# A change to a kernel

A Trainium2 kernel in Tile for eight cores. Each change is traced through the code before it is run; then its result is given, and at the end why.

## The inputs

From the reference program:

~~~python
D_MODEL = 1024
BATCH = 1
SEQ = 256
DEPTH = 2
PLE_DIM = 256
FOX_HEADS = 8
FOX_HEAD_DIM = 64
FOX_WIDTH = FOX_HEADS * FOX_HEAD_DIM
Q_BLOCK = 128
POOL_WINDOWS = (2, 4, 8, 16)
POOL_GROUPS = 4
POOL_GROUP_DIM = 128
POOL_WIDTH = POOL_GROUPS * POOL_GROUP_DIM
GDN_HEADS = 4
GDN_HEAD_DIM = 128
GDN_WIDTH = GDN_HEADS * GDN_HEAD_DIM
GDN_CONV = 4
GDN_CHUNK = 64
N_BRANCHES = 3
IN_SPLITS = (3 * FOX_WIDTH, FOX_HEADS, POOL_WIDTH, 3 * GDN_WIDTH, GDN_HEADS, GDN_HEADS, GDN_WIDTH, N_BRANCHES * D_MODEL)
IN_WIDTH = sum(IN_SPLITS)
PEER_HEADS = 8
PEER_KEYS = 128
PEER_N_EXPERTS = PEER_KEYS * PEER_KEYS
PEER_QUERY_DIM = 256
PEER_HALF = PEER_QUERY_DIM // 2
PEER_TOPK = 16
PEER_TOKEN_BLOCK = 128
DEEPNORM_ALPHA = (2 * DEPTH) ** 0.25
DEEPNORM_BETA = (8 * DEPTH) ** -0.25
LN_EPS = 1e-5
RMS_EPS = 1e-6
L2_EPS = 1e-6
kernel_name = "hybrid_fox_pool_gdn_peer_deepnorm"
~~~

The reference program's inputs, by name, type and shape, before any split over the cores:

~~~text
x: bfloat16 [1, 256, 1024]
p: bfloat16 [2, 1, 256, 256]
w_in: bfloat16 [2, 1024, 7184]
fox_fb: bfloat16 [2, 8]
pool_w: bfloat16 [2, 4, 128, 128]
pool_scale: bfloat16 [2, 512]
gdn_conv: bfloat16 [2, 4, 1, 1536]
gdn_a_log: bfloat16 [2, 4]
gdn_dt_bias: bfloat16 [2, 4]
gdn_norm: bfloat16 [2, 128]
w_branch: bfloat16 [2, 3, 512, 1024]
w_out: bfloat16 [2, 1024, 1024]
ln1_g: bfloat16 [2, 1024]
ln1_b: bfloat16 [2, 1024]
peer_wq: bfloat16 [2, 1024, 2048]
peer_k1: bfloat16 [2, 8, 128, 128]
peer_k2: bfloat16 [2, 8, 128, 128]
peer_u: bfloat16 [2, 16384, 1024]
peer_v: bfloat16 [2, 16384, 1024]
ple_gate: bfloat16 [2, 1024, 1024]
ple_proj: bfloat16 [2, 256, 1024]
ln2_g: bfloat16 [2, 1024]
ln2_b: bfloat16 [2, 1024]
~~~

## The kernel

This version passes the check below. Parts that the changes do not touch are left out, as marked.

~~~python
from contextlib import ExitStack
import ml_dtypes
import numpy as np
import concourse.bass as bass
from concourse import mybir
BF = mybir.dt.bfloat16
F32 = mybir.dt.float32
U32 = mybir.dt.uint32
A = mybir.AluOpType
AF = mybir.ActivationFunctionType
AXX = mybir.AxisListType.X
ALL = ("core_a", "core_b", "hbm")
PAIR = ("core_a", "core_b")
GROUPS = [list(range(8))]
NL = 2
ALPHA = 4 ** 0.25
NEG = -1e30
def input_shard_spec():
    return {
        "fox_fb": (None, ALL),
        "pool_w": (None, PAIR, None, "hbm"),
        "pool_scale": (None, ALL),
# ... lines 23 to 50 left out
        same = (p // (2 * b)) == (f // (2 * b))
# ... lines 52 to 57 left out
        src, dst = t[:, None], t[None, :]
# ... lines 59 to 66 left out
def kernel(tc, ins, outs):
    nc = tc.nc
    V, S, G, T, SP = nc.vector, nc.scalar, nc.gpsimd, nc.tensor, nc.sync
# ... lines 70 to 74 left out
    with ExitStack() as es:
        cst = es.enter_context(tc.sbuf_pool(name="cst", bufs=1))
        wp = es.enter_context(tc.sbuf_pool(name="wp", bufs=1))
# ... lines 78 to 86 left out
        def sb(shape, dt, name, pool=None, **k):
            return (pool or ap_).tile(shape, dt, name=name, tag=k.pop("tag", name), **k)
        def ps(shape, dt=F32, tag="p"):
            return psum[tag].tile(shape, dt, name="ps_" + tag, tag=tag)
        def exchange(dst, src, **pat):
            with tc.collective(replica_groups=GROUPS, shared_outs=[dst], sems=1) as cc:
                (recv,) = cc.sems
                inc = cc.remote_dma_broadcast_einops(dst, src, remote_sem=recv, **pat)
                cc.wait_inc(recv, inc, acquire=[dst])
        bulk = []
        gate = []
        def load(dst, src, pace=4):
            ins_ = SP.dma_start(out=dst, in_=src)
            ins_ = getattr(ins_, "ins", ins_)
            info = mybir.DependencyInfo(mybir.DependencyClass.Sync, mybir.DependencyReason.DATA)
            if gate:
                tc.add_manual_dep(ins_, gate[-1].name, info, reason="start of a bulk load")
            if len(bulk) >= pace:
                tc.add_manual_dep(ins_, bulk[-pace].name, info, reason="pace of bulk loads")
            bulk.append(ins_)
# ... lines 107 to 109 left out
        def preload(func):
            S.activation(junk[:], zero1[:], func)
        def warm(n):
            p = ps([128, 512], tag="t")
            for _ in range(n):
                T.matmul(p[:], lhsT=wz[:, 0:128], rhs=wz[:], start=True, stop=True)
        AG = dict(repeat="R p f -> S p R f")
# ... lines 117 to 123 left out
        S.dma_start(out=mats[:, 0:4, :], in_=mats_d[:, 0:4, :])
# ... lines 125 to 128 left out
        prowb = sb([12, 128], BF, "prowb", cst)
        G.memset(prowb[:], 0.0)
        w_in = ins["w_in"]
        def load_w_in(l):
            def cols(dst, c0, n):
                load(dst, w_in[l, :, bass.ds(c0, n)].rearrange("(k p) c -> p k c", p=128), 2 if l else 6)
            wfba = sb([128, 8, 3], BF, f"wfba{l}", wp)
# ... lines 136 to 143 left out
            if l == 0:
                cv = ins["gdn_conv"]
                def cvrow(dst, c0, n):
                    SP.dma_start(out=dst, in_=cv[:, :, 0, bass.ds(c0, n)].rearrange("l j c -> (l j) c"))
                cvrow(prow[0:8, :], h * 128 + 512, 128)
                cvrow(prow[8:16, :], h * 128, 128)
                cvrow(prow[16:24, 0:64], pid * 64 + 1024, 64)
                cvrow(prow[16:24, 64:128], h * 128 - (pid % 2) * 64 + 1088, 64)
                for i, n in enumerate(("fox_fb", "gdn_a_log", "gdn_dt_bias")):
                    S.dma_start(out=prs[:, i, :], in_=ins[n][:, 0:1].rearrange("l o -> o l").partition_broadcast(128))
            cols(wg[:, :, 128:256], h * 128 + 2056, 128)
            cols(wg[:, :, 256:320], pid * 64 + 3080, 64)
            cols(wg[:, :, 320:384], h * 256 - pid * 64 + 3144, 64)
            if l == 0:
                S.dma_start(out=mats[:, 4:11, :], in_=mats_d[:, 4:11, :])
            for i in range(3):
                cols(wf[:, :, i * 64 : i * 64 + 64], pid * 64 + 512 * i, 64)
            cols(wg[:, :, 384:448], pid * 64 + 3600, 64)
            cols(wpl[:], h * 128 + 1544, 128)
            for i in range(3):
                cols(wgt[:, :, i * 128 : i * 128 + 128], pid * 128 + 4112 + 1024 * i, 128)
            return wfba, wg, wf, wpl, wgt
        w0 = load_w_in(0)
        xo = sb([128, 2, 128], BF, "xo")
        SP.dma_start(out=xo[:], in_=ins["x"][0, :, bass.ds(pid * 128, 128)].rearrange("(b p) c -> p b c", p=128))
        band = sb([128, 2, 256], BF, "band", cst)
        SP.dma_start(out=band[:], in_=band_d[bass.ds((pid // 2) * 256, 256), :].rearrange("(b p) c -> p b c", p=128))
        icnt = sb([128, 256], F32, "icnt", cst)
        SP.dma_start(out=icnt[64:128, :], in_=icnt_d[bass.ds((pid // 2) * 64, 64), :])
        lnr = sb([128, NL, 4, 128], BF, "lnr", tag="e2")
        for i, n in enumerate(("ln1_g", "ln1_b", "ln2_g", "ln2_b")):
            SP.dma_start(out=prowb[2 * i : 2 * i + 2, :], in_=ins[n][:, :])
        SP.dma_start(out=prowb[8:10, 0:64], in_=ins["gdn_norm"][:, :])
        SP.dma_start(out=prowb[10:12, 64:128], in_=ins["pool_scale"][:, :])
        for i, n in enumerate(("ln1_g", "ln1_b", "ln2_g", "ln2_b")):
            SP.dma_start(out=lnr[:, :, i, :], in_=ins[n][:, :].partition_broadcast(128))
        onesb = sb([128, 1], BF, "onesb", cst)
        V.memset(onesb[:], 1.0)
        ones = sb([128, 128], BF, "ones", cst)
        V.memset(ones[:], 1.0)
        wz = sb([128, 512], BF, "wz", cst)
        V.memset(wz[:], 0.0)
        identf = sb([128, 128], F32, "identf", cst)
        V.tensor_copy(identf[:], ident)
        nhalf = sb([128, 2], F32, "nhalf", cst)
        G.memset(nhalf[:], -0.5)
# ... lines 190 to 209 left out
        def make_diag(l, eng):
            dg = sb([128, 12, 128], BF, "dg")
            eng.tensor_tensor(
                dg[:].rearrange("p (c j) f -> p c j f", c=3),
                ident.unsqueeze(1).unsqueeze(1).to_broadcast([128, 3, 4, 128]),
                prm[:].rearrange("p (c l j) -> p l c j", c=3, l=2)[:, l].unsqueeze(3).to_broadcast([128, 3, 4, 128]),
                op=A.mult,
            )
            return dg
# ... lines 219 to 221 left out
        G.iota(iorep[:], [[1, 128], [0, 16]], base=0, channel_multiplier=0, allow_small_or_imprecise_dtypes=True)
        lnf = sb([128, NL, 4, 128], F32, "lnf", cst)
        prmb = sb([128, 12], F32, "prmb", cst)
        zn = sb([128, NL], F32, "zn", cst)
        def late_setup():
            pprm = ps([128, 12], BF, "t")
            T.transpose(pprm[:], prowb[:], ident[0:12, 0:12])
            V.tensor_copy(prmb[:], pprm[:])
            V.tensor_scalar(zn[:], prmb[:, 8:10], 0.5, None, op0=A.mult)
            V.tensor_scalar(ah[:], xo[:], ALPHA, None, op0=A.mult)
            G.tensor_scalar(lnf[:, 0], lnr[:, 0], ALPHA, None, op0=A.mult)
            G.tensor_scalar(lnf[:, 1, 0:2], lnr[:, 1, 0:2], ALPHA, None, op0=A.mult)
            G.tensor_scalar(lnf[:, 1, 2:4], lnr[:, 1, 2:4], 1.0, None, op0=A.mult)
        def load_rest_a(l):
            w = {}
            w["wbA"] = sb([128, 8, 128], BF, f"wbA{l}", wp, tag="wbA")
            w["wbB"] = sb([64, 8, 128], BF, f"wbB{l}", wp, tag="wbB")
            wb = ins["w_branch"]
            for n in range(3):
                dst = w["wbB"][:] if n == 2 else w["wbA"][n * 64 : n * 64 + 64]
                load(dst, wb[l, n].rearrange("(r p) c -> p r c", p=64))
            w["wpw"] = sb([128, 64], BF, f"wpw{l}", wp, tag="wpw")
            load(w["wpw"][:], ins["pool_w"][l, 0])
            w["wo"] = sb([128, 8, 128], BF, f"wo{l}", wp, tag="wo")
            load(w["wo"][:], ins["w_out"][l].rearrange("(k p) c -> p k c", p=128))
            return w
        def load_rest_b(l, w):
            w["wq"] = sb([128, 8, 256], BF, f"wq{l}", wp, tag="wq")
            load(w["wq"][:], ins["peer_wq"][l].rearrange("(k p) c -> p k c", p=128))
            w["kk"] = sb([128, 2, 128], BF, f"kk{l}", wp, tag="kk")
            load(w["kk"][:, 0], ins["peer_k1"][l, 0])
            load(w["kk"][:, 1], ins["peer_k2"][l, 0])
            w["plg"] = sb([128, 8, 128], BF, f"plg{l}", wp, tag="plg")
            load(w["plg"][:], ins["ple_gate"][l].rearrange("(k p) c -> p k c", p=128))
            w["plp"] = sb([128, 2, 128], BF, f"plp{l}", wp, tag="plp")
            load(w["plp"][:], ins["ple_proj"][l].rearrange("(k p) c -> p k c", p=128))
            w["pin"] = sb([128, 2, 256], BF, f"pin{l}", wp, tag="pin")
            load(w["pin"][:], ins["p"][l, 0].rearrange("(b p) c -> p b c", p=128))
            return w
        def load_u(l):
            us = []
            for j in range(16):
                u = sb([128, 1024], BF, f"u{l}_{j}", sp_, tag="ustg")
                load(u[:], ins["peer_u"][l, j * 128 : (j + 1) * 128, :])
                us.append(u)
            return us
        def load_v(l):
            vs = []
            for j in range(16):
                v = sb([128, 1024], BF, f"v{l}_{j}", *((sp_,) if j < 6 else (vp,)), tag="ustg" if j < 6 else "v")
                load(v[:], ins["peer_v"][l, j * 128 : (j + 1) * 128, :])
                vs.append(v)
            return vs
        def small(name, n=2, dt=F32):
            return sb([128, n], dt, name)
        def mixer(l, hT, ah, wts, dg, rest):
            wfba, wg, wf, wpl, wgt = wts
            L = {"rest": rest, "us": us0}
            def proj(dst, w, c0, n, ks=range(8)):
                for k in ks:
                    T.matmul(dst, lhsT=w[:, k, c0 : c0 + n], rhs=hT[:, k, :], start=k == 0, stop=k == 7)
            def blk(b):
                return slice(b * 128, b * 128 + 128)
            def fill_gen():
# ... lines 286 to 300 left out
                thv = sb([128, 256], F32, "thv")
# ... lines 302 to 369 left out
                for n in range(3):
                    if n == 1:
# ... lines 372 to 381 left out
                        exchange(L["ag1"][:], pl1[:], **AG)
                        yield
                    pg = ps([128, 256])
                    proj(pg[:], wgt, n * 128, 128, range(4))
                    yield
                    proj(pg[:], wgt, n * 128, 128, range(4, 8))
                    S.activation(thg[:, n, :], pg[:], AF.Tanh, scale=0.5)
                    yield
                L["uts"] = []
                for j in range(16):
                    if j == 12:
                        L["prep"] = prep_peer(l, L["rest"])
                        yield
                    ut = sb([128, 8, 128], BF, f"ut{l}_{j}", up, tag="ut")
                    p = ps([128, 8, 128], BF, "t")
                    for k in range(8):
                        T.transpose(p[:, k, :], L["us"][j][:, k * 128 : (k + 1) * 128], ident)
                    (V.tensor_copy if j % 2 else S.copy)(ut[:], p[:])
                    L["uts"].append(ut)
                    yield
            fg = fill_gen()
            def fill(n):
                for _ in range(n):
                    if next(fg, "end") == "end":
                        break
            vT = sb([128, 256], BF, "vT")
            fqk = sb([64, 2, 256], BF, "fqk")
# ... lines 409 to 418 left out
            X = sb([128, 2, 2], F32, "spx")
# ... lines 420 to 435 left out
            V.tensor_tensor(ghl[:, 1], gsf[:], ghl[:, 0], op=A.subtract)
            def gcol(dst, kind, mat, b, start=False, stop=False):
                for i in range(2):
                    T.matmul(dst, lhsT=ghl[:, i, kind, b : b + 1].to_broadcast([128, 128]), rhs=mat, start=start and i == 0, stop=stop and i == 1)
# ... lines 440 to 451 left out
            def conv(i):
                pc = ps([128, 256], tag="g")
                for j in range(4):
                    T.matmul(pc[:], lhsT=dg[:, 4 * i + j, :], rhs=xp[:, i, j : j + 256], start=j == 0, stop=j == 3)
                th = sb([128, 256], F32, f"thk{i}")
                S.activation(th[:], pc[:], AF.Tanh, scale=0.5)
                V.scalar_tensor_tensor(kq[:, i, :], th[:], 1.0, pc[:], op0=A.add, op1=A.mult)
# ... lines 459 to 498 left out
            BT = sb([128, 7, 2, 128], BF, "BT", tag="d4")
# ... lines 500 to 568 left out
            on = sb([128, 2, 64], BF, "on")
            for b in range(2):
                V.tensor_scalar(on[:, b, :], po[:, b, 0:64], ft[:, b : b + 1], None, op0=A.mult)
            fill(5)
            pon = ps([64, 256], BF, "g")
            for b in range(2):
                T.transpose(pon[:, blk(b)], on[:, b, :], ident)
# ... lines 576 to 579 left out
            while "ag1" not in L:
                fill(1)
            def branch(w, a, lo, hi):
                p = ps([128, 256], tag="g")
                for R in range(8):
                    T.matmul(p[:], lhsT=w[lo:hi, R, :], rhs=a[lo:hi, R, :], start=R == 0, stop=R == 7)
                return p
            m0 = sb([128, 256], F32, "m0")
            m1 = sb([128, 256], F32, "m1")
            p = branch(rest["wbA"], L["ag1"], 0, 64)
            V.scalar_tensor_tensor(m0[:], thg[:, 0, :], 1.0, p[:], op0=A.add, op1=A.mult)
            p = branch(rest["wbA"], L["ag1"], 64, 128)
            V.scalar_tensor_tensor(m1[:], thg[:, 1, :], 1.0, p[:], op0=A.add, op1=A.mult)
            V.tensor_tensor(m0[:], m0[:], m1[:], op=A.add)
            fill(3)
            p = branch(rest["wbB"], ag2, 0, 64)
            m2 = sb([128, 256], F32, "m2", tag="thv")
            V.scalar_tensor_tensor(m2[:], thg[:, 2, :], 1.0, p[:], op0=A.add, op1=A.mult)
            mg = sb([128, 256], BF, "mg")
            V.tensor_tensor(mg[:], m0[:], m2[:], op=A.add)
            mT = sb([128, 8, 256], BF, "mT", tag="b4")
            exchange(mT[:], mg[:], **AG)
            fill(5)
            y = sb([128, 2, 128], F32, "y")
            for b in range(2):
# ... lines 605 to 609 left out
            return y, L
        def ln_core(l, which, y, bs, gap):
            n = len(bs)
            b0 = bs[0]
            st = sb([128, 2, 6], F32, f"lnst{b0}")
            for i, b in enumerate(bs):
                V.bn_stats(st[:, i, :], y[:, b, :])
            sta = sb([128, 8, 12], F32, f"lnsta{b0}")
            exchange(sta[:, :, 0 : 6 * n], st[:, 0:n].rearrange("p a b -> p (a b)"), **AG)
            gap()
            mv = sb([128, 2, 2], F32, f"lnmv{b0}")
            for i in range(n):
                V.bn_aggr(mv[:, i, :], sta[:, :, 6 * i : 6 * i + 6])
            rstd = small(f"lnrstd{b0}")
            V.tensor_scalar(rstd[:, 0:n], mv[:, 0:n, 1], 1e-5, None, op0=A.add)
            G.tensor_tensor(rstd[:, 0:n], rstd[:, 0:n], nhalf[:, 0:n], op=A.pow)
            xh = sb([128, 2, 128], F32, f"xh{b0}")
            for i, b in enumerate(bs):
                V.tensor_scalar(xh[:, i, :], y[:, b, :], mv[:, i, 0:1], rstd[:, i : i + 1], op0=A.subtract, op1=A.mult)
            return xh
        def ln_rows(l, which, n):
            return [lnf[:, l, 2 * which + i, :].unsqueeze(1).to_broadcast([128, n, 128]) for i in range(2)]
        def ln_T(l, which, xh, n):
            p = ps([128, 2, 128], tag="g")
            for i in range(n):
                T.transpose(p[:, i, :], xh[:, i, :], identf[:])
            c = which * 4 + l
            return p[:, 0:n].rearrange("p a b -> p (a b)"), prmb[:, c : c + 1], prmb[:, c + 2 : c + 3]
        def ln1(l, y, fill):
            xh = ln_core(l, 0, y, (0, 1), lambda: fill(5))
            hi = sb([128, 256], BF, "ho")
            hx = sb([128, 256], F32, "hx", tag="zg")
            lo = sb([128, 256], BF, "hl", tag="pl1")
            p, g, b = ln_T(l, 0, xh, 2)
            S.activation(hi[:, 0:128], p[:, 0:128], AF.Identity, scale=g, bias=b)
            V.tensor_scalar(hi[:, 128:256], p[:, 128:256], g, b, op0=A.mult, op1=A.add)
            S.activation(hx[:, 0:128], p[:, 0:128], AF.Identity, scale=g, bias=b)
            V.tensor_scalar(hx[:, 128:256], p[:, 128:256], g, b, op0=A.mult, op1=A.add)
            V.tensor_tensor(lo[:], hx[:], hi[:], op=A.subtract)
            hT = sb([128, 8, 256], BF, "hT", tag="hT1")
            hL = sb([128, 8, 256], BF, "hL", tag="a4")
            with tc.collective(replica_groups=GROUPS, shared_outs=[hT[:], hL[:]], sems=2) as cc:
                r1, r2 = cc.sems
                i1 = cc.remote_dma_broadcast_einops(hT[:], hi[:], remote_sem=r1, **AG)
                i2 = cc.remote_dma_broadcast_einops(hL[:], lo[:], remote_sem=r2, **AG)
                cc.wait_inc(r1, i1, acquire=[hT[:]])
                cc.wait_inc(r2, i2, acquire=[hL[:]])
            fill(30)
            warm(4)
            ah = sb([128, 2, 128], F32, "ah", tag="ah1")
            rows = ln_rows(l, 0, 2)
            G.tensor_tensor(ah[:], xh[:], rows[0], op=A.mult)
            G.tensor_tensor(ah[:], ah[:], rows[1], op=A.add)
            return hT, ah, hL
        def ln2_block(l, y, b, last, hT, ah):
            xh = ln_core(l, 1, y, (b,), lambda: None)
            yield
            rows = ln_rows(l, 1, 1)
            if last:
                hf = sb([128, 128], F32, f"hf32{b}")
                V.tensor_tensor(hf[:], xh[:, 0], lnf[:, l, 2, :], op=A.mult)
                hb = sb([128, 128], BF, f"hb{b}")
                V.tensor_tensor(hb[:], hf[:], lnf[:, l, 3, :], op=A.add)
                fin = sb([128, 8, 128], BF, f"fin{b}", tag=f"fr{b}")
                exchange(fin[:], hb[:], **AG)
                SP.dma_start(out=out[0, b * 128 : b * 128 + 128, :], in_=fin[:].rearrange("p r c -> p (r c)"))
                return
            p, g, bb = ln_T(l, 1, xh, 1)
            ho = sb([128, 128], BF, f"ho2{b}")
            S.activation(ho[:], p, AF.Identity, scale=g, bias=bb)
            exchange(hT[:, :, b * 128 : b * 128 + 128], ho[:], **AG)
            G.tensor_tensor(ah[:, b, :], xh[:, 0], lnf[:, l, 2, :], op=A.mult)
            G.tensor_tensor(ah[:, b, :], ah[:, b, :], lnf[:, l, 3, :], op=A.add)
        def prep_peer(l, rest):
            kT = sb([128, 2, 128], BF, "kT")
            p = ps([128, 2, 128], BF)
            for i in range(2):
                T.transpose(p[:, i, :], rest["kk"][:, i, :], ident)
            V.tensor_copy(kT[:], p[:])
            p = ps([128, 2, 256], BF)
            for b in range(2):
                for k in range(2):
                    T.transpose(p[:, k, b * 128 : b * 128 + 128], rest["pin"][:, b, k * 128 : k * 128 + 128], ident)
            pT = sb([128, 2, 256], BF, "pT", tag="fqk")
            V.tensor_copy(pT[:], p[:])
            pe = ps([128, 2, 128])
            for b in range(2):
                for k in range(2):
                    T.matmul(pe[:, b, :], lhsT=pT[:, k, b * 128 : b * 128 + 128], rhs=rest["plp"][:, k, :], start=k == 0, stop=k == 1)
            pj = sb([128, 2, 128], F32, "pj")
            V.tensor_scalar(pj[:], pe[:], 0.5, None, op0=A.mult)
            return kT, pj
        def peer(l, hT, hL, ah, L):
            rest, uts = L["rest"], L["uts"]
            kT, pj = L["prep"]
            preload(AF.Gelu)
            gact = sb([128, 16, 256], BF, "gact")
            def act(j0, j1):
                for jp in range(j0, j1):
                    p = ps([128, 2, 256])
                    for jj in range(2):
                        for k in range(8):
                            T.matmul(p[:, jj, :], lhsT=uts[2 * jp + jj][:, k, :], rhs=hT[:, k, :], start=k == 0, stop=k == 7)
                    S.activation(gact[:, 2 * jp : 2 * jp + 2, :], p[:], AF.Gelu)
# ... lines 714 to 727 left out
            for b in range(2):
                for i in range(2):
                    T.matmul(psc_[b][:, i, :], lhsT=qT[:, i, b * 128 : b * 128 + 128], rhs=kT[:, i, :], start=True, stop=False)
                    T.matmul(psc_[b][:, i, :], lhsT=qL[:, i, b * 128 : b * 128 + 128], rhs=kT[:, i, :], start=False, stop=True)
            d3s = {}
            def topk(b):
# ... lines 734 to 736 left out
                for i in range(2):
                    s_, v_, x_, t_ = psc_[b][:, i, :], vals[:, i, :], idx[:, i, :], tmp[:, i, :]
                    V.max(v_[:, 0:8], s_)
                    V.match_replace(t_, v_[:, 0:8], s_, NEG)
                    V.max(v_[:, 8:16], t_)
                cand = sb([128, 16, 16], F32, f"cand{b}", tag=("dec", "pr")[b])
                V.tensor_tensor(
                    cand[:],
                    vals[:, 0, :].unsqueeze(2).to_broadcast([128, 16, 16]),
                    vals[:, 1, :].unsqueeze(1).to_broadcast([128, 16, 16]),
                    op=A.add,
                )
                for i in range(2):
                    s_, v_, x_, t_ = psc_[b][:, i, :], vals[:, i, :], idx[:, i, :], tmp[:, i, :]
                    V.max_index(x_[:, 0:8], v_[:, 0:8], s_)
                    V.max_index(x_[:, 8:16], v_[:, 8:16], t_)
                xr = sb([128, 2, 16, 16], BF, f"xr{b}", tag="xr")
                S.copy(xr[:], idx[:].unsqueeze(3).to_broadcast([128, 2, 16, 16]))
                yield
                tv = sb([128, 16], F32, f"tv{b}")
                pos = sb([128, 16], U32, f"pos{b}")
                ctmp = sb([128, 256], F32, "ctmp", tag="thv")
                c_ = cand[:].rearrange("p a b -> p (a b)")
                V.max(tv[:, 0:8], c_)
                V.match_replace(ctmp[:], tv[:, 0:8], c_, NEG)
                V.max(tv[:, 8:16], ctmp[:])
                V.max_index(pos[:, 0:8], tv[:, 0:8], c_)
                V.max_index(pos[:, 8:16], tv[:, 8:16], ctmp[:])
                ntm = small(f"ntm{b}", 1)
                V.tensor_scalar(ntm[:], tv[:, 0:1], -1.0, None, op0=A.mult)
                wt = sb([128, 16], F32, f"wt{b}")
                wsum = small(f"wsum{b}", 1)
                G.tensor_scalar(ntm[:], ntm[:], 0.5, None, op0=A.mult)
                th = sb([128, 16], F32, f"wth{b}")
                S.activation(th[:], tv[:], AF.Tanh, bias=ntm[:], scale=0.5)
                yield
                G.tensor_scalar(wt[:], th[:], 1.0, None, op0=A.add)
                G.tensor_scalar(th[:], th[:], -1.0, 1.0, op0=A.mult, op1=A.add)
                kd = sb([128, 2, 16], U32, f"kd{b}")
                V.tensor_scalar(kd[:, 0, :], pos[:], 4, None, op0=A.logical_shift_right)
                V.tensor_scalar(kd[:, 1, :], pos[:], 15, None, op0=A.bitwise_and)
                kf = sb([128, 2, 16], BF, f"kf{b}")
                V.tensor_copy(kf[:], kd[:])
                eq = sb([128, 2, 16, 16], BF, f"eq{b}", tag="eq")
                V.tensor_tensor(
                    eq[:],
                    kf[:].unsqueeze(2).to_broadcast([128, 2, 16, 16]),
                    iorep[:, 0:16, :].unsqueeze(1).to_broadcast([128, 2, 16, 16]),
                    op=A.is_equal,
                )
                V.reciprocal(th[:], th[:])
                G.tensor_tensor(wt[:], wt[:], th[:], op=A.mult)
                V.tensor_tensor(eq[:], eq[:], xr[:], op=A.mult)
                R3 = sb([128, 3, 16], BF, f"R3{b}")
                n = 8
                while n > 1:
                    V.tensor_tensor(eq[:, :, 0:n, :], eq[:, :, 0:n, :], eq[:, :, n : 2 * n, :], op=A.add)
                    n //= 2
                V.tensor_tensor(R3[:, 0:2, :], eq[:, :, 0, :], eq[:, :, 1, :], op=A.add)
                V.tensor_reduce(wsum[:], wt[:], axis=AXX, op=A.add)
                V.reciprocal(wsum[:], wsum[:])
                V.tensor_scalar(R3[:, 2, :], wt[:], wsum[:], None, op0=A.mult)
                yield
                pr3 = ps([16, 3, 128], BF, "t")
                for f in range(3):
                    T.transpose(pr3[:, f, :], R3[:, f, :], ident)
                src3 = sb([16, 8, 3, 16], BF, f"src3{b}")
                V.tensor_copy(src3[:], pr3[:].rearrange("p f (s t) -> p s f t", s=8))
                d3 = sb([128, 3, 16], BF, f"d3{b}")
                exchange(d3[:].rearrange("p a b -> p (a b)"), src3[:].rearrange("p s f t -> p s (f t)"), rearrange="R j S f -> S (R j) f")
                d3s[b] = d3
            Wr, OO = {}, {}
            def onehots(b):
                def bc(f):
                    return d3s[b][:, f, :].unsqueeze(1).to_broadcast([128, 128, 16])
                O2 = sb([128, 128, 16], BF, "O2", tag="a4")
                V.tensor_tensor(O2[:], iorep[:], bc(1), op=A.is_equal)
                O1 = sb([128, 128, 16], BF, "O1", tag="b4")
                V.tensor_tensor(O1[:], iorep[:], bc(0), op=A.is_equal)
                V.tensor_tensor(O1[:], O1[:], bc(2), op=A.mult)
                OO[b] = O2, O1
            def build_w(b):
                O2, O1 = OO[b]
                Ws = sb([128, 8, 16, 16], BF, f"Ws{b}", tag=("d4", "Ws1")[b])
                for q in range(4):
                    p = ps([128, 4, 128], tag="g")
                    for t in range(4):
                        T.matmul(p[:, t, :], lhsT=O2[:, :, 4 * q + t], rhs=O1[:, :, 4 * q + t], start=True, stop=True)
                    dst = Ws[:].rearrange("p s i t -> p t (s i)")[:, 4 * q : 4 * q + 4, :]
                    (S.copy if q % 2 else V.tensor_copy)(dst, p[:])
                wr = sb([128, 8, 256], BF, f"Wr{b}", tag=("c4", "Wr1")[b])
                exchange(wr[:], Ws[:].rearrange("p s i t -> p s (i t)"), **A2A)
                Wr[b] = wr
            def gate_mul(b):
                gb = gact[:, :, b * 128 : b * 128 + 128].rearrange("p j (r t) -> p j r t", t=16)
                wb = Wr[b][:].rearrange("p r (j t) -> p j r t", t=16)
                for q in range(4):
                    V.tensor_tensor(gb[:, 4 * q : 4 * q + 4], gb[:, 4 * q : 4 * q + 4], wb[:, 4 * q : 4 * q + 4], op=A.mult)
            base = sb([128, 2, 128], F32, "base", tag="thz")
            def ple():
                ppg = ps([128, 2, 128])
                for b in range(2):
                    for k in range(8):
                        T.matmul(ppg[:, b, :], lhsT=hT[:, k, b * 128 : b * 128 + 128], rhs=rest["plg"][:, k, :], start=k == 0, stop=k == 7)
                thp = sb([128, 2, 128], F32, "thp", tag="kqs")
                S.activation(thp[:], ppg[:], AF.Tanh, scale=0.5)
                G.tensor_tensor(base[:], thp[:], pj[:], op=A.mult)
                G.tensor_tensor(base[:], base[:], pj[:], op=A.add)
                G.tensor_tensor(base[:], base[:], ah[:], op=A.add)
            def step(g):
                next(g, None)
            tk = [topk(0), topk(1)]
            act(1, 2)
            step(tk[0])
            act(2, 3)
            step(tk[0])
            act(3, 4)
            step(tk[0])
            step(tk[0])
            act(4, 5)
            step(tk[1])
            onehots(0)
            act(5, 7)
            build_w(0)
            step(tk[1])
            act(7, 8)
            step(tk[1])
            ple()
            step(tk[1])
            gate_mul(0)
            y = sb([128, 2, 128], F32, "y2", tag="y")
            frs = []
            nhT = nah = None
            if l < NL - 1:
                nhT = sb([128, 8, 256], BF, "hT", tag="hT0")
                nah = sb([128, 2, 128], F32, "ah", tag="ah0")
            def finish(b):
                p = ps([128, 128], tag="g")
                for R in range(8):
                    T.matmul(p[:], lhsT=ident, rhs=frs[b][:, R, :], start=R == 0, stop=R == 7)
                V.tensor_tensor(y[:, b, :], base[:, b, :], p[:], op=A.add)
                yield from ln2_block(l, y, b, l == NL - 1, nhT, nah)
            fin0 = finish(0)
            for b in range(2):
                fo = sb([128, 8, 128], BF, f"fo{b}", tag=("thg", "e2")[b])
                pv = [ps([128, 512]) for _ in range(2)]
                for j in range(16):
                    if b == 0 and j == 2:
                        onehots(1)
                    if b == 0 and j == 12:
                        build_w(1)
                    if b and j == 6:
                        next(fin0, None)
                    if b and j == 13:
                        next(fin0, None)
                    for hf in range(2):
                        T.matmul(pv[hf][:], lhsT=gact[:, j, b * 128 : b * 128 + 128], rhs=vs[j][:, hf * 512 : hf * 512 + 512], start=j == 0, stop=j == 15)
                for hf in range(2):
                    (S.copy if hf else V.tensor_copy)(fo[:].rearrange("p s c -> p (s c)")[:, hf * 512 : hf * 512 + 512], pv[hf][:])
                fr = sb([128, 8, 128], BF, f"fr{b}")
                exchange(fr[:], fo[:], **A2A)
                frs.append(fr)
                if b == 0:
                    gate_mul(1)
            warm(8)
            for _ in finish(1):
                warm(6)
            if l < NL - 1:
                warm(8)
            return nhT, nah, nxt
        rest0 = load_rest_a(0)
        us0 = load_u(0)
        load_rest_b(0, rest0)
        with tc.manual_schedule(engines={mybir.EngineType.PE, mybir.EngineType.DVE, mybir.EngineType.Activation}):
            nxt = (w0, dg, rest0)
            for l in range(NL):
                y, L = mixer(l, hT, ah, *nxt)
                hT, ah, hL = ln1(l, y, L["fill"])
                hT, ah, nxt = peer(l, hT, hL, ah, L)
~~~

## The check

Each version is built for the chip and then run in the instruction-level simulator with its race detector on. The run must end, and the outputs must be finite and agree with the reference within bounds. A version can fail by a data race, a semaphore race, a deadlock, NaN or inf, wrong values, a read of memory that it has not written, or a refusal by the build. The simulator fills memory that was never written with NaN and refuses most reads of bytes that still belong to an earlier tile. Tile gives a tile its slot at its first write; tiles of one tag take their slots in the order in which the code first writes them, while other ready work may be reordered; a deadlock over slots is found when the kernel is built.

## Change 1, to the kernel above

~~~diff
--- before.py
+++ after.py
@@ -156,6 +156,10 @@
             cols(wg[:, :, 320:384], h * 256 - pid * 64 + 3144, 64)
             if l == 0:
                 S.dma_start(out=mats[:, 4:11, :], in_=mats_d[:, 4:11, :])
+                for i, n in enumerate(("ln1_g", "ln1_b", "ln2_g", "ln2_b")):
+                    SP.dma_start(out=prowb[2 * i : 2 * i + 2, :], in_=ins[n][:, :])
+                SP.dma_start(out=prowb[8:10, 0:64], in_=ins["gdn_norm"][:, :])
+                SP.dma_start(out=prowb[10:12, 64:128], in_=ins["pool_scale"][:, :])
             for i in range(3):
                 cols(wf[:, :, i * 64 : i * 64 + 64], pid * 64 + 512 * i, 64)
             cols(wg[:, :, 384:448], pid * 64 + 3600, 64)
@@ -170,13 +174,7 @@
         SP.dma_start(out=band[:], in_=band_d[bass.ds((pid // 2) * 256, 256), :].rearrange("(b p) c -> p b c", p=128))
         icnt = sb([128, 256], F32, "icnt", cst)
         SP.dma_start(out=icnt[64:128, :], in_=icnt_d[bass.ds((pid // 2) * 64, 64), :])
-        lnr = sb([128, NL, 4, 128], BF, "lnr", tag="e2")
-        for i, n in enumerate(("ln1_g", "ln1_b", "ln2_g", "ln2_b")):
-            SP.dma_start(out=prowb[2 * i : 2 * i + 2, :], in_=ins[n][:, :])
-        SP.dma_start(out=prowb[8:10, 0:64], in_=ins["gdn_norm"][:, :])
-        SP.dma_start(out=prowb[10:12, 64:128], in_=ins["pool_scale"][:, :])
-        for i, n in enumerate(("ln1_g", "ln1_b", "ln2_g", "ln2_b")):
-            SP.dma_start(out=lnr[:, :, i, :], in_=ins[n][:, :].partition_broadcast(128))
+        lnr = sb([128, NL, 4, 128], BF, "lnr", tag="Wr1")
         onesb = sb([128, 1], BF, "onesb", cst)
         V.memset(onesb[:], 1.0)
         ones = sb([128, 128], BF, "ones", cst)
@@ -229,9 +227,6 @@
             V.tensor_copy(prmb[:], pprm[:])
             V.tensor_scalar(zn[:], prmb[:, 8:10], 0.5, None, op0=A.mult)
             V.tensor_scalar(ah[:], xo[:], ALPHA, None, op0=A.mult)
-            G.tensor_scalar(lnf[:, 0], lnr[:, 0], ALPHA, None, op0=A.mult)
-            G.tensor_scalar(lnf[:, 1, 0:2], lnr[:, 1, 0:2], ALPHA, None, op0=A.mult)
-            G.tensor_scalar(lnf[:, 1, 2:4], lnr[:, 1, 2:4], 1.0, None, op0=A.mult)
         def load_rest_a(l):
             w = {}
             w["wbA"] = sb([128, 8, 128], BF, f"wbA{l}", wp, tag="wbA")
@@ -242,21 +237,21 @@
                 load(dst, wb[l, n].rearrange("(r p) c -> p r c", p=64))
             w["wpw"] = sb([128, 64], BF, f"wpw{l}", wp, tag="wpw")
             load(w["wpw"][:], ins["pool_w"][l, 0])
+            w["kk"] = sb([128, 2, 128], BF, f"kk{l}", wp, tag="kk")
+            load(w["kk"][:, 0], ins["peer_k1"][l, 0])
+            load(w["kk"][:, 1], ins["peer_k2"][l, 0])
+            w["plp"] = sb([128, 2, 128], BF, f"plp{l}", wp, tag="plp")
+            load(w["plp"][:], ins["ple_proj"][l].rearrange("(k p) c -> p k c", p=128))
+            w["pin"] = sb([128, 2, 256], BF, f"pin{l}", wp, tag="pin")
+            load(w["pin"][:], ins["p"][l, 0].rearrange("(b p) c -> p b c", p=128))
             w["wo"] = sb([128, 8, 128], BF, f"wo{l}", wp, tag="wo")
             load(w["wo"][:], ins["w_out"][l].rearrange("(k p) c -> p k c", p=128))
             return w
         def load_rest_b(l, w):
             w["wq"] = sb([128, 8, 256], BF, f"wq{l}", wp, tag="wq")
             load(w["wq"][:], ins["peer_wq"][l].rearrange("(k p) c -> p k c", p=128))
-            w["kk"] = sb([128, 2, 128], BF, f"kk{l}", wp, tag="kk")
-            load(w["kk"][:, 0], ins["peer_k1"][l, 0])
-            load(w["kk"][:, 1], ins["peer_k2"][l, 0])
             w["plg"] = sb([128, 8, 128], BF, f"plg{l}", wp, tag="plg")
             load(w["plg"][:], ins["ple_gate"][l].rearrange("(k p) c -> p k c", p=128))
-            w["plp"] = sb([128, 2, 128], BF, f"plp{l}", wp, tag="plp")
-            load(w["plp"][:], ins["ple_proj"][l].rearrange("(k p) c -> p k c", p=128))
-            w["pin"] = sb([128, 2, 256], BF, f"pin{l}", wp, tag="pin")
-            load(w["pin"][:], ins["p"][l, 0].rearrange("(b p) c -> p b c", p=128))
             return w
         def load_u(l):
             us = []
@@ -389,9 +384,12 @@
                     yield
                 L["uts"] = []
                 for j in range(16):
-                    if j == 12:
-                        L["prep"] = prep_peer(l, L["rest"])
+                    if j == 3:
+                        pg = prep_peer(l, L["rest"], L)
+                        next(pg, None)
                         yield
+                    if j == 5:
+                        next(pg, None)
                     ut = sb([128, 8, 128], BF, f"ut{l}_{j}", up, tag="ut")
                     p = ps([128, 8, 128], BF, "t")
                     for k in range(8):
@@ -569,7 +567,7 @@
             on = sb([128, 2, 64], BF, "on")
             for b in range(2):
                 V.tensor_scalar(on[:, b, :], po[:, b, 0:64], ft[:, b : b + 1], None, op0=A.mult)
-            fill(5)
+            fill(4)
             pon = ps([64, 256], BF, "g")
             for b in range(2):
                 T.transpose(pon[:, blk(b)], on[:, b, :], ident)
@@ -591,7 +589,7 @@
             p = branch(rest["wbA"], L["ag1"], 64, 128)
             V.scalar_tensor_tensor(m1[:], thg[:, 1, :], 1.0, p[:], op0=A.add, op1=A.mult)
             V.tensor_tensor(m0[:], m0[:], m1[:], op=A.add)
-            fill(3)
+            fill(1)
             p = branch(rest["wbB"], ag2, 0, 64)
             m2 = sb([128, 256], F32, "m2", tag="thv")
             V.scalar_tensor_tensor(m2[:], thg[:, 2, :], 1.0, p[:], op0=A.add, op1=A.mult)
@@ -630,21 +628,21 @@
         def ln_rows(l, which, n):
             return [lnf[:, l, 2 * which + i, :].unsqueeze(1).to_broadcast([128, n, 128]) for i in range(2)]
         def ln_T(l, which, xh, n):
-            p = ps([128, 2, 128], tag="g")
+            p = [ps([128, 128], tag="g") for _ in range(n)]
             for i in range(n):
-                T.transpose(p[:, i, :], xh[:, i, :], identf[:])
+                T.transpose(p[i][:], xh[:, i, :], identf[:])
             c = which * 4 + l
-            return p[:, 0:n].rearrange("p a b -> p (a b)"), prmb[:, c : c + 1], prmb[:, c + 2 : c + 3]
+            return p, prmb[:, c : c + 1], prmb[:, c + 2 : c + 3]
         def ln1(l, y, fill):
-            xh = ln_core(l, 0, y, (0, 1), lambda: fill(5))
+            xh = ln_core(l, 0, y, (0, 1), lambda: fill(6))
             hi = sb([128, 256], BF, "ho")
             hx = sb([128, 256], F32, "hx", tag="zg")
             lo = sb([128, 256], BF, "hl", tag="pl1")
             p, g, b = ln_T(l, 0, xh, 2)
-            S.activation(hi[:, 0:128], p[:, 0:128], AF.Identity, scale=g, bias=b)
-            V.tensor_scalar(hi[:, 128:256], p[:, 128:256], g, b, op0=A.mult, op1=A.add)
-            S.activation(hx[:, 0:128], p[:, 0:128], AF.Identity, scale=g, bias=b)
-            V.tensor_scalar(hx[:, 128:256], p[:, 128:256], g, b, op0=A.mult, op1=A.add)
+            S.activation(hi[:, 0:128], p[0][:], AF.Identity, scale=g, bias=b)
+            V.tensor_scalar(hi[:, 128:256], p[1][:], g, b, op0=A.mult, op1=A.add)
+            S.activation(hx[:, 0:128], p[0][:], AF.Identity, scale=g, bias=b)
+            V.tensor_scalar(hx[:, 128:256], p[1][:], g, b, op0=A.mult, op1=A.add)
             V.tensor_tensor(lo[:], hx[:], hi[:], op=A.subtract)
             hT = sb([128, 8, 256], BF, "hT", tag="hT1")
             hL = sb([128, 8, 256], BF, "hL", tag="a4")
@@ -655,7 +653,10 @@
                 cc.wait_inc(r1, i1, acquire=[hT[:]])
                 cc.wait_inc(r2, i2, acquire=[hL[:]])
             fill(30)
-            warm(4)
+            if l == 0:
+                G.tensor_scalar(lnf[:, 0], lnr[:, 0], ALPHA, None, op0=A.mult)
+                G.tensor_scalar(lnf[:, 1, 0:2], lnr[:, 1, 0:2], ALPHA, None, op0=A.mult)
+                G.tensor_scalar(lnf[:, 1, 2:4], lnr[:, 1, 2:4], 1.0, None, op0=A.mult)
             ah = sb([128, 2, 128], F32, "ah", tag="ah1")
             rows = ln_rows(l, 0, 2)
             G.tensor_tensor(ah[:], xh[:], rows[0], op=A.mult)
@@ -676,11 +677,11 @@
                 return
             p, g, bb = ln_T(l, 1, xh, 1)
             ho = sb([128, 128], BF, f"ho2{b}")
-            S.activation(ho[:], p, AF.Identity, scale=g, bias=bb)
+            S.activation(ho[:], p[0][:], AF.Identity, scale=g, bias=bb)
             exchange(hT[:, :, b * 128 : b * 128 + 128], ho[:], **AG)
             G.tensor_tensor(ah[:, b, :], xh[:, 0], lnf[:, l, 2, :], op=A.mult)
             G.tensor_tensor(ah[:, b, :], ah[:, b, :], lnf[:, l, 3, :], op=A.add)
-        def prep_peer(l, rest):
+        def prep_peer(l, rest, L):
             kT = sb([128, 2, 128], BF, "kT")
             p = ps([128, 2, 128], BF)
             for i in range(2):
@@ -692,13 +693,14 @@
                     T.transpose(p[:, k, b * 128 : b * 128 + 128], rest["pin"][:, b, k * 128 : k * 128 + 128], ident)
             pT = sb([128, 2, 256], BF, "pT", tag="fqk")
             V.tensor_copy(pT[:], p[:])
+            yield
             pe = ps([128, 2, 128])
             for b in range(2):
                 for k in range(2):
                     T.matmul(pe[:, b, :], lhsT=pT[:, k, b * 128 : b * 128 + 128], rhs=rest["plp"][:, k, :], start=k == 0, stop=k == 1)
             pj = sb([128, 2, 128], F32, "pj")
             V.tensor_scalar(pj[:], pe[:], 0.5, None, op0=A.mult)
-            return kT, pj
+            L["prep"] = kT, pj
         def peer(l, hT, hL, ah, L):
             rest, uts = L["rest"], L["uts"]
             kT, pj = L["prep"]
@@ -737,8 +739,11 @@
                 for i in range(2):
                     s_, v_, x_, t_ = psc_[b][:, i, :], vals[:, i, :], idx[:, i, :], tmp[:, i, :]
                     V.max(v_[:, 0:8], s_)
+                    yield
                     V.match_replace(t_, v_[:, 0:8], s_, NEG)
+                    yield
                     V.max(v_[:, 8:16], t_)
+                    yield
                 cand = sb([128, 16, 16], F32, f"cand{b}", tag=("dec", "pr")[b])
                 V.tensor_tensor(
                     cand[:],
@@ -746,55 +751,72 @@
                     vals[:, 1, :].unsqueeze(1).to_broadcast([128, 16, 16]),
                     op=A.add,
                 )
+                yield
                 for i in range(2):
                     s_, v_, x_, t_ = psc_[b][:, i, :], vals[:, i, :], idx[:, i, :], tmp[:, i, :]
                     V.max_index(x_[:, 0:8], v_[:, 0:8], s_)
+                    yield
                     V.max_index(x_[:, 8:16], v_[:, 8:16], t_)
-                xr = sb([128, 2, 16, 16], BF, f"xr{b}", tag="xr")
+                    yield
+                xr = sb([128, 2, 16, 16], BF, f"xr{b}", tag=("xr", "m0")[b])
                 S.copy(xr[:], idx[:].unsqueeze(3).to_broadcast([128, 2, 16, 16]))
-                yield
                 tv = sb([128, 16], F32, f"tv{b}")
                 pos = sb([128, 16], U32, f"pos{b}")
-                ctmp = sb([128, 256], F32, "ctmp", tag="thv")
+                ctmp = sb([128, 256], F32, f"ctmp{b}", tag=("thv", "ctmp")[b])
                 c_ = cand[:].rearrange("p a b -> p (a b)")
                 V.max(tv[:, 0:8], c_)
+                yield
                 V.match_replace(ctmp[:], tv[:, 0:8], c_, NEG)
+                yield
                 V.max(tv[:, 8:16], ctmp[:])
+                yield
                 V.max_index(pos[:, 0:8], tv[:, 0:8], c_)
+                yield
                 V.max_index(pos[:, 8:16], tv[:, 8:16], ctmp[:])
+                yield
                 ntm = small(f"ntm{b}", 1)
                 V.tensor_scalar(ntm[:], tv[:, 0:1], -1.0, None, op0=A.mult)
+                yield
                 wt = sb([128, 16], F32, f"wt{b}")
                 wsum = small(f"wsum{b}", 1)
                 G.tensor_scalar(ntm[:], ntm[:], 0.5, None, op0=A.mult)
                 th = sb([128, 16], F32, f"wth{b}")
                 S.activation(th[:], tv[:], AF.Tanh, bias=ntm[:], scale=0.5)
-                yield
                 G.tensor_scalar(wt[:], th[:], 1.0, None, op0=A.add)
                 G.tensor_scalar(th[:], th[:], -1.0, 1.0, op0=A.mult, op1=A.add)
                 kd = sb([128, 2, 16], U32, f"kd{b}")
                 V.tensor_scalar(kd[:, 0, :], pos[:], 4, None, op0=A.logical_shift_right)
+                yield
                 V.tensor_scalar(kd[:, 1, :], pos[:], 15, None, op0=A.bitwise_and)
+                yield
                 kf = sb([128, 2, 16], BF, f"kf{b}")
                 V.tensor_copy(kf[:], kd[:])
-                eq = sb([128, 2, 16, 16], BF, f"eq{b}", tag="eq")
+                yield
+                eq = sb([128, 2, 16, 16], BF, f"eq{b}", tag=("eq", "fqk")[b])
                 V.tensor_tensor(
                     eq[:],
                     kf[:].unsqueeze(2).to_broadcast([128, 2, 16, 16]),
                     iorep[:, 0:16, :].unsqueeze(1).to_broadcast([128, 2, 16, 16]),
                     op=A.is_equal,
                 )
+                yield
                 V.reciprocal(th[:], th[:])
+                yield
                 G.tensor_tensor(wt[:], wt[:], th[:], op=A.mult)
                 V.tensor_tensor(eq[:], eq[:], xr[:], op=A.mult)
+                yield
                 R3 = sb([128, 3, 16], BF, f"R3{b}")
                 n = 8
                 while n > 1:
                     V.tensor_tensor(eq[:, :, 0:n, :], eq[:, :, 0:n, :], eq[:, :, n : 2 * n, :], op=A.add)
+                    yield
                     n //= 2
                 V.tensor_tensor(R3[:, 0:2, :], eq[:, :, 0, :], eq[:, :, 1, :], op=A.add)
+                yield
                 V.tensor_reduce(wsum[:], wt[:], axis=AXX, op=A.add)
+                yield
                 V.reciprocal(wsum[:], wsum[:])
+                yield
                 V.tensor_scalar(R3[:, 2, :], wt[:], wsum[:], None, op0=A.mult)
                 yield
                 pr3 = ps([16, 3, 128], BF, "t")
@@ -802,6 +824,7 @@
                     T.transpose(pr3[:, f, :], R3[:, f, :], ident)
                 src3 = sb([16, 8, 3, 16], BF, f"src3{b}")
                 V.tensor_copy(src3[:], pr3[:].rearrange("p f (s t) -> p s f t", s=8))
+                yield
                 d3 = sb([128, 3, 16], BF, f"d3{b}")
                 exchange(d3[:].rearrange("p a b -> p (a b)"), src3[:].rearrange("p s f t -> p s (f t)"), rearrange="R j S f -> S (R j) f")
                 d3s[b] = d3
@@ -823,7 +846,7 @@
                     for t in range(4):
                         T.matmul(p[:, t, :], lhsT=O2[:, :, 4 * q + t], rhs=O1[:, :, 4 * q + t], start=True, stop=True)
                     dst = Ws[:].rearrange("p s i t -> p t (s i)")[:, 4 * q : 4 * q + 4, :]
-                    (S.copy if q % 2 else V.tensor_copy)(dst, p[:])
+                    (V.tensor_copy if q == 3 else S.copy)(dst, p[:])
                 wr = sb([128, 8, 256], BF, f"Wr{b}", tag=("c4", "Wr1")[b])
                 exchange(wr[:], Ws[:].rearrange("p s i t -> p s (i t)"), **A2A)
                 Wr[b] = wr
@@ -846,24 +869,21 @@
             def step(g):
                 next(g, None)
             tk = [topk(0), topk(1)]
-            act(1, 2)
-            step(tk[0])
-            act(2, 3)
-            step(tk[0])
-            act(3, 4)
-            step(tk[0])
-            step(tk[0])
-            act(4, 5)
-            step(tk[1])
+            order = [0] * 3 + [0, 1] * 60
+            n_act = 1
+            for n, b in enumerate(order):
+                if n % 9 == 0 and n_act < 6:
+                    act(n_act, n_act + 1)
+                    n_act += 1
+                step(tk[b])
             onehots(0)
-            act(5, 7)
+            act(6, 7)
             build_w(0)
-            step(tk[1])
+            onehots(1)
             act(7, 8)
-            step(tk[1])
+            build_w(1)
+            gate_mul(0)
             ple()
-            step(tk[1])
-            gate_mul(0)
             y = sb([128, 2, 128], F32, "y2", tag="y")
             frs = []
             nhT = nah = None
@@ -881,10 +901,6 @@
                 fo = sb([128, 8, 128], BF, f"fo{b}", tag=("thg", "e2")[b])
                 pv = [ps([128, 512]) for _ in range(2)]
                 for j in range(16):
-                    if b == 0 and j == 2:
-                        onehots(1)
-                    if b == 0 and j == 12:
-                        build_w(1)
                     if b and j == 6:
                         next(fin0, None)
                     if b and j == 13:
@@ -898,14 +914,18 @@
                 frs.append(fr)
                 if b == 0:
                     gate_mul(1)
-            warm(8)
+            if l < NL - 1:
+                warm(8)
             for _ in finish(1):
-                warm(6)
+                if l < NL - 1:
+                    warm(6)
             if l < NL - 1:
                 warm(8)
             return nhT, nah, nxt
         rest0 = load_rest_a(0)
         us0 = load_u(0)
+        for i, n in enumerate(("ln1_g", "ln1_b", "ln2_g", "ln2_b")):
+            SP.dma_start(out=lnr[:, :, i, :], in_=ins[n][:, :].partition_broadcast(128))
         load_rest_b(0, rest0)
         with tc.manual_schedule(engines={mybir.EngineType.PE, mybir.EngineType.DVE, mybir.EngineType.Activation}):
             nxt = (w0, dg, rest0)
~~~

### Trace

1. Hunks in order.
 - `load_w_in`: six `prowb` DMAs move into `if l == 0`.
 - `lnr`: tag "e2" becomes "Wr1". Its four loads move after `load_u(0)`. Its three `lnf` scalings move from `late_setup` to `ln1` under `l == 0`.
 - `load_rest_a` takes `kk`, `plp` and `pin` from `load_rest_b`.
 - `fill_gen`: `prep_peer` becomes a generator started at j == 3 and ended at j == 5. Fills change 5→4, 3→1, and 5→6 in the `ln1` gap.
 - `ln_T`: one PSUM tile becomes n tiles of tag "g". `warm(4)` is dropped.
 - `topk`: many yields. The b = 1 tiles of `xr`, `ctmp` and `eq` use tags "m0", "ctmp" and "fqk".
 - `build_w`: copies split differently over ScalarE and VectorE.
 - Driver: an `order` list. `onehots(1)` and `build_w(1)` come before the value loop, and `gate_mul(0)` before `ple()`. The last layer loses its warm matmuls.

2. `prowb`. `G.memset(prowb[:], 0.0)` precedes `w0 = load_w_in(0)`, so the tile exists and the DMAs are traced after the memset. The rows are 0:8, 8:10 and 10:12, as before. The reader is `T.transpose(pprm[:], prowb[:], ...)` in `late_setup`, and Tile orders it after the writes.

3. `lnr` in "Wr1". It takes 2·4·128·2 = 2048 bytes; `wr` for b = 1 takes 8·256·2 = 4096, so the slot does not grow. First writes of the tag go `lnr` (after `load_u(0)`), `wr` of layer 0, `wr` of layer 1. Could a remote write into `wr` land on an `lnr` still being read? Its readers are the three `G.tensor_scalar` lines in `ln1(0)`, traced before `peer(0)`, and the exchange names `shared_outs=[dst]`, so the slot must be released first.

4. `lnf`. The writes cover `[:, 0]`, `[:, 1, 0:2]` and `[:, 1, 2:4]`, which is all of it. The first printed read is `rows[0]` in `ln1(0)`, directly after them. `ln2_block` and layer 1 read later. Nothing printed reads `lnf` between `late_setup` and there.

5. `kk`, `plp`, `pin`. Layer 0 writes them in `rest0 = load_rest_a(0)`, under the same keys, before the mixer is traced. For layer 1 the call site is left out. `nxt` is returned by `peer`, and `prep_peer(0)` finishes in the mixer and `ln1` fills before that, so a reload in `peer` finds its readers already traced.

6. `prep_peer` as a generator. At j = 3, `next(pg, None)` makes `kT` and `pT` and stops at the bare `yield`. At j = 5 it resumes, makes `pj`, sets `L["prep"]` and ends. The earlier `pg` is a PSUM tile of the projection loop and is not used after it, so reusing the name is harmless. The j loop still yields 16 + 1 = 17 times. `peer` reads `L["prep"]` after `fill(5)`, `fill(6)` and `fill(30)`, 41 calls, more than the 17 plus the few left in the gate loop.

7. `pT` on tag "fqk", now from j = 3. If j = 3 were reached before the last `fqk` read, the fixed engine orders could cycle. The `fqk` reads are in omitted lines, but `po` is complete when `on` is formed. After that comes `while "ag1" not in L`, whose exchange is at n == 1, ahead of the whole j loop. The printed shape puts j = 3 late; the exact fill position is not printed.

8. Fewer fills before `thg[:, 2, :]`. Is it still written before `m2` reads it? After the exchange's yield, n = 1 and n = 2 take two calls each. `m1` reads `thg[:, 1, :]` with no fill after the `while`, so the passing code must already be past n = 1 there, and the loop cannot be what supplies it. How far past depends on omitted fills; the new counts lose one call before `m1` and three before `m2`. This stays a possibility that the printed lines do not establish.

9. `ln_T`. For n = 2, two "g" tiles are written by two transposes. ScalarE reads `p[0]` and VectorE reads `p[1]`. Two live tiles never share a bank, so the two readers avoid the bank collision that the Trainium skill's PSUM page describes. Even with one "g" slot, ScalarE's reads of `p[0]` do not wait on `p[1]`, so the release can happen. `ln2_block` takes `p[0][:]`, [128, 128], matching `ho`.

10. `topk` step count. Yields: 6 in the first loop, 1 after `cand` (7), 4 index yields (11), 5 candidate yields (16), `ntm` (17), `kd`, `kd`, `kf`, `eq` (21), reciprocal (22), product (23), halvings n = 8, 4, 2 (26), `R3` (27), reduce (28), reciprocal (29), weight (30), `src3` (31). Call 32 runs the exchange and sets `d3s[b]`. `order` gives tk[0] 63 calls and tk[1] 60, so both finish. Acts fire at n = 0, 9, 18, 27, 36 for 1 to 5, then 6 and 7 follow explicitly; each runs once.

11. Interleaved tags. With both generators live, a shared single slot would cycle on VectorE. `cand` is split "dec"/"pr", `xr` "xr"/"m0", `ctmp` "thv"/"ctmp", `eq` "eq"/"fqk". Small tiles carry b in their names. Sizes: `xr` 1024 bytes against `m0` 1024; `eq` 1024 against `pT` 1024. `m0` and `pT` have had all their reads traced by then. The declarations of `vals`, `idx` and `tmp` are left out, so whether `tmp` is per b is not shown.

12. PSUM of the scores. `psc_[b]` is last read by `max_index` for i = 1, tk[0]'s 10th call and tk[1]'s too, well before `pr3` at call 31. Acts already ran in the passing order while scores were held, and the new order holds them no longer in terms of acts.

13. One-hots. `O2` and `O1` of b = 1 reuse "a4" and "b4" after `build_w(0)`'s matmuls, which precede `onehots(1)` in trace order; nothing in those matmuls depends on the later VectorE writes. `Ws` and `wr` have separate tags per b. `gate_mul(0)` comes after act(7, 8) and `Wr[0]`; `gate_mul(1)` after block 0's matmuls and `Wr[1]`. `S.copy` from PSUM to SBUF is legal.

14. Warm matmuls write only PSUM that nobody reads, so dropping them changes no value. `finish(1)` is still exhausted by its `for`. The only visible space growth is the 1 KiB "ctmp" tag.

15. Weighing. No printed line shows a certain fault. The open points are the fill count before `thg[:, 2, :]` and the unseen `tmp` declaration; either would be decisive if wrong. The riskiest new access is b = 1's interleaved scratch, closed where printed by `tag=("thv", "ctmp")[b]` and its siblings. The forecast is a pass, with those two reservations.

Verdict before the run: it passes the check (chance of passing: 69 in 100).

### Result

The version passed the check.

## Why change 1 passed

A near version deadlocked:

~~~text
concourse.bass_interp.DeadlockException: Deadlock detected!
Tile xr1_1293 (needed by I-1294, InstTensorCopy from kernel.py::762) is waiting for a slot of tag 'xr' of pool 'act' (bufs=1); all of that tag's slots are held by xr0_1281.
If the tiles on a line above must be live at the same time, raise bufs= for their tag or give some of them another tag.
Core 0, ins I-1316, InstActivation from kernel.py::715 deadlocked waiting for instruction I-1294, InstTensorCopy from kernel.py::762 to start in instruction I-1316
Core 0, ins I-1326, InstActivation from kernel.py::784 deadlocked waiting for instruction I-1316, InstActivation from kernel.py::715 to start in instruction I-1326
[cut]
~~~

From that version to this one:

~~~diff
--- before.py
+++ after.py
@@ -759,9 +759,9 @@
                     V.max_index(x_[:, 8:16], v_[:, 8:16], t_)
                     yield
-                xr = sb([128, 2, 16, 16], BF, f"xr{b}", tag="xr")
+                xr = sb([128, 2, 16, 16], BF, f"xr{b}", tag=("xr", "m0")[b])
                 S.copy(xr[:], idx[:].unsqueeze(3).to_broadcast([128, 2, 16, 16]))
                 tv = sb([128, 16], F32, f"tv{b}")
                 pos = sb([128, 16], U32, f"pos{b}")
-                ctmp = sb([128, 256], F32, "ctmp", tag="thv")
+                ctmp = sb([128, 256], F32, f"ctmp{b}", tag=("thv", "ctmp")[b])
                 c_ = cand[:].rearrange("p a b -> p (a b)")
                 V.max(tv[:, 0:8], c_)
@@ -793,5 +793,5 @@
                 V.tensor_copy(kf[:], kd[:])
                 yield
-                eq = sb([128, 2, 16, 16], BF, f"eq{b}", tag="eq")
+                eq = sb([128, 2, 16, 16], BF, f"eq{b}", tag=("eq", "fqk")[b])
                 V.tensor_tensor(
                     eq[:],
~~~

The easiest break is the one-slot scratch shared by the two interleaved `topk` generators. With `order = [0] * 3 + [0, 1] * 60`, call k of `tk[1]` runs after 3 + k calls of `tk[0]`. `xr1` is first written in call 12, when `tk[0]` has made 15. But `xr0` is last read in call 23 (`V.tensor_tensor(eq[:], eq[:], xr[:], op=A.mult)`), after the reciprocal of `th`, whose `S.activation` stands in call 18.

Activation is under `manual_schedule`. With one tag "xr", the copy I-1294 waits for `xr0` and stands ahead of I-1316, which stands ahead of I-1326; the message prints this chain. By the line numbers that the diff gives, line 715 is the Gelu of `act` and line 784 the tanh of `topk`. So I-1316 is the Gelu fired at n = 27, just after `xr1` at n = 26, and I-1326 is the tanh of `tk[0]`, at n = 31. So the slot's release lies behind its own waiter. `tag=("xr", "m0")[b]` breaks the cycle, since `xr1` then does not wait for `xr0`.

`eq` needs its split too (not run). `eq1` would be written after 24 calls of `tk[0]`, while the last read of `eq0` is in call 27, later on the same ordered VectorE. The rule, one slot and a fixed engine order, comes from the message and the code.

On a chip. No chip run of this version is shown, and a pass in the simulator leaves that open.

The trace in hindsight. The forecast was right. Step 11 decided it, by the split tags. Step 11, "a shared single slot would cycle on VectorE": for `xr` the waiter is the ScalarE copy and the cycle passes through Activation. For `ctmp` the counts give no cycle between the generators: `ctmp1` is first written in `tk[1]` call 13, after `tk[0]` call 16, the last read of `ctmp0`. Of the three tags that this change splits, only `eq` fits the words; `cand`, split already, would fit them too, since `cand1` is first written after `tk[0]` call 10 and `cand0` is last read in call 15. Step 12, "holds them no longer in terms of acts": false for b = 0; its last score read, call 10 at n = 15, follows two acts, against one before. For b = 1 it is three against four. The pass settles the fill count of step 8 and the `tmp` doubt. Steps 5, 7, 8 and 11 leaned on left-out lines.

To carry over. When two generators that ran one after the other are interleaved on manually scheduled engines, check for each one-slot tag that the first copy's last access, read or write, is issued before the second copy's first write, following the chain through every engine between them.
